# A change to a kernel

A Trainium2 kernel in Tile. Each change is traced through the code before it is run; then its result is given, and at the end why.

## The inputs

From the reference program:

~~~python
D_MODEL = 2048
BATCH = 1
SEQ = 512
DEPTH = 1
CONV_WIDTH = D_MODEL // 2
CONV_KERNEL = 31
N_HEADS = 8
HEAD_DIM = D_MODEL // (4 * N_HEADS)
V_DIM = 2 * HEAD_DIM
ATTN_WIDTH = N_HEADS * V_DIM
QK_WIDTH = 2 * N_HEADS * HEAD_DIM
Q_BLOCK = 128
NORM_EPS = 1e-6
SPLITS = (CONV_WIDTH, CONV_WIDTH, CONV_WIDTH, QK_WIDTH, QK_WIDTH, ATTN_WIDTH, ATTN_WIDTH, D_MODEL, D_MODEL)
IN_WIDTH = 3 * CONV_WIDTH + 2 * QK_WIDTH + 2 * ATTN_WIDTH + 2 * D_MODEL
kernel_name = "hybrid_conformer_conv_diff_attn_gated_merge"
_first_inputs = setup_inputs
_narrow_inputs = setup_inputs
~~~

The reference program's inputs, by name, type and shape:

~~~text
x: float32 [1, 512, 2048]
c: float32 [1, 2048]
w_ada: float32 [1, 2048, 6144]
b_ada: float32 [1, 6144]
g_pre: float32 [1, 2048]
g_post: float32 [1, 2048]
w_in: float32 [1, 2048, 11264]
conv_w: float32 [1, 31, 1024]
conv_b: float32 [1, 1024]
cn_g: float32 [1, 1024]
cn_b: float32 [1, 1024]
w_conv_out: float32 [1, 1024, 2048]
lam_q1: float32 [1, 64]
lam_k1: float32 [1, 64]
lam_q2: float32 [1, 64]
lam_k2: float32 [1, 64]
subln_g: float32 [1, 128]
w_attn_out: float32 [1, 1024, 2048]
w_o: float32 [1, 2048, 2048]
~~~

## The kernel

This version passes the check below.

~~~python
from collections import deque
from contextlib import ExitStack, nullcontext
import concourse.bass as bass
import concourse.tile as tile
from concourse import mybir
from concourse.masks import make_identity
from concourse._compat import with_exitstack
F32 = mybir.dt.float32
F32R = mybir.dt.float32r
I32 = mybir.dt.int32
AF = mybir.ActivationFunctionType
ALU = mybir.AluOpType
PSUM = bass.MemoryType.PSUM
P = 128
D = 2048
S = 512
KT = D // P
NT = S // P
CW = 1024
CK = 31
NH = 8
HD = 64
AW = 1024
EPS = 1e-6
LAM0 = 0.8 - 0.6
C_CV, C_CG, C_CZ, C_Q, C_K, C_V, C_AZ, C_MC, C_MA = (
    0, 1024, 2048, 3072, 4096, 5120, 6144, 7168, 9216)
V_BADA, V_GPRE, V_N0, V_CB, V_CNG, V_CNB, V_SUB, V_N = 0, 32, 48, 48, 56, 64, 72, 73
NPAGE = 59
NTEMP = 14
NTEMP2 = 12
PUMP = 5
BG = 0
PACE = True
PUMP2 = 3
YP = 3
NASIDE = 4
LAG = 5
SKIP = 4
RES = 8
AR = 7
ST = (3, 6, 6, 6, 13, 10)
GROUPS = ((0, 128, 16), (128, 128, 16), (256, 256, 16), (512, 256, 16), (768, 256, 16),
          (1024, 512, 12), (1536, 512, 0))
@with_exitstack
def hybrid_trunk(ctx: ExitStack, tc: tile.TileContext, x, c, w_ada, b_ada, g_pre, g_post, w_in,
                 conv_w, conv_b, cn_g, cn_b, w_conv_out, lam_q1, lam_k1, lam_q2, lam_k2,
                 subln_g, w_attn_out, w_o, out):
    nc = tc.nc
    ctx.enter_context(nc.allow_low_precision(reason="float32 operands as sums of two float32r parts"))
    x2, out2 = x[0], out[0]
    w_ada2, b_ada2 = w_ada[0], b_ada[0]
    cpool = ctx.enter_context(tc.tile_pool(name="cpool", bufs=1))
    pp = ctx.enter_context(tc.tile_pool(name="pp", bufs=NPAGE))
    sp = ctx.enter_context(tc.tile_pool(name="sp", bufs=4))
    dram = ctx.enter_context(tc.tile_pool(name="dram", bufs=1, space=bass.MemoryType.DRAM))
    front = ctx.enter_context(ExitStack())
    wp = ctx.enter_context(tc.tile_pool(name="wp", bufs=3))
    def page(name, dt=F32):
        return pp.tile([P, S], dt, tag="pg", name=name)
    ident = cpool.tile([P, P], F32, name="ident")
    make_identity(nc, ident)
    ones = cpool.tile([P, P], F32, name="ones")
    nc.vector.memset(ones, 1.0)
    dist = cpool.tile([P, S], F32, name="dist")
    disti = page("disti", I32)
    nc.gpsimd.iota(disti, pattern=[[1, S]], base=-(S - P), channel_multiplier=-1)
    nc.vector.tensor_copy(dist, disti)
    nc.gpsimd.affine_select(out=dist, in_=dist, compare_op=ALU.is_ge, fill=-1e30,
                            base=S - P, pattern=[[-1, S]], channel_multiplier=1)
    crow = cpool.tile([16, P], F32, name="crow")
    nc.sync.dma_start(out=crow, in_=c[0].rearrange("(r q) -> r q", q=P))
    xs = [[page(f"x_{t}_{j}") for j in range(4)] for t in range(NT)]
    vrow = page("vrow")
    def row_load(src, r0, n):
        nc.sync.dma_start(out=vrow[r0:r0 + n, :P], in_=src.rearrange("(r q) -> r q", q=P))
    for t in range(NT):
        for j in range(4):
            nc.sync.dma_start(out=xs[t][j], in_=x2[t * P:(t + 1) * P, j * 512:(j + 1) * 512])
        if t == 0:
            row_load(b_ada2[:2 * D], V_BADA, 32)
            row_load(g_pre[0], V_GPRE, 16)
    lamv = cpool.tile([P, 4, HD], F32, name="lamv")
    vrow2 = cpool.tile([P, P], F32, name="vrow2")
    vec = cpool.tile([P, V_N], F32, name="vec")
    cw = cpool.tile([P, CK * 8], F32, name="cw")
    cact = cpool.tile([P, KT], F32, name="cact")
    def small(n, name):
        return sp.tile([P, n], F32, tag=f"sm{n}", bufs=1 if n > 16 else 8, name=name)
    def rsqrt(z, n, name):
        y = small(n, f"{name}_y")
        t = small(n, f"{name}_t")
        yi, zi = y.bitcast(I32), z.bitcast(I32)
        nc.vector.tensor_single_scalar(yi, zi, 1, op=ALU.logical_shift_right)
        nc.vector.tensor_scalar(yi, yi, -1.0, 1597463007.0, op0=ALU.mult, op1=ALU.add)
        for _ in range(3):
            nc.vector.tensor_tensor(t, y, y, op=ALU.mult)
            nc.vector.scalar_tensor_tensor(t, t, -0.5, z, op0=ALU.mult, op1=ALU.mult)
            nc.vector.scalar_tensor_tensor(y, t, 1.5, y, op0=ALU.add, op1=ALU.mult)
        return y
    def rsqrt1(z, name):
        y, t, zh = [small(1, f"{name}_{n}") for n in "yth"]
        yi, zi = y.bitcast(I32), z.bitcast(I32)
        nc.vector.tensor_single_scalar(yi, zi, 1, op=ALU.logical_shift_right)
        nc.vector.tensor_scalar(yi, yi, -1.0, 1597463007.0, op0=ALU.mult, op1=ALU.add)
        nc.vector.tensor_scalar_mul(zh, z, -0.5)
        for _ in range(3):
            nc.vector.scalar_tensor_tensor(t, y, zh, y, op0=ALU.mult, op1=ALU.mult)
            nc.vector.scalar_tensor_tensor(y, t, 1.5, y, op0=ALU.add, op1=ALU.mult)
        return y
    def paced(instruction):
        if PACE:
            tc.stamp_issue_order_token(instruction.ins, "paced")
        return instruction
    def split(src, hi, lo, scale=None, pace=False):
        if scale is None:
            nc.scalar.copy(hi, src)
            i = nc.vector.tensor_tensor(lo, src, hi.bitcast(F32), op=ALU.subtract)
            if pace:
                paced(i)
        else:
            nc.scalar.mul(hi, src, scale)
            nc.vector.scalar_tensor_tensor(lo, src, scale, hi.bitcast(F32), op0=ALU.mult, op1=ALU.subtract)
    def wraw(src, k0, nk, c0, ncols, name):
        raw = wp.tile([P, nk, ncols], F32, tag="wr", name=f"wr_{name}")
        nc.sync.dma_start(out=raw, in_=src.rearrange("(t p) n -> p t n", p=P)[:, k0:k0 + nk, c0:c0 + ncols])
        return raw
    def wsplit(raw, name, pace=False):
        shape = list(raw.shape)
        hi = wp.tile(shape, F32R, tag="wh", name=f"wh_{name}")
        lo = wp.tile(shape, F32R, tag="wl", name=f"wl_{name}")
        split(raw, hi, lo, pace=pace)
        return hi, lo
    def mm3(ps, a, b, start, stop, more=False, order=None):
        for i, (p, q) in enumerate(((0, 0), (0, 1), (1, 0))):
            mm = nc.tensor.matmul(ps, a[p], b[q], start=start and i == 0, stop=stop and i == 2,
                                  skip_group_check=more)
            if order:
                order(mm)
        return mm
    h = [None] * KT
    part = [None] * 16
    u = [None] * 8
    def interleave(*gens):
        gens = [[g, n, 0] for g, n in gens]
        while gens:
            g = min(gens, key=lambda e: (e[2] + 1) / e[1])
            g[2] += 1
            if next(g[0], StopIteration) is StopIteration:
                gens.remove(g)
    with tc.tile_pool(name="ps0", bufs=1, space=PSUM) as ps0, tc.tile_pool(name="ap", bufs=1) as ap:
        def gbank(name):
            return ps0.tile([P, S], F32, tag="g", bufs=4, name=name)
        def mbank(name):
            return ps0.tile([P, S], F32, tag="m", bufs=4, name=name)
        cT = cpool.tile([P, KT], F32, name="cT")
        pc = mbank("pc")
        nc.tensor.transpose(pc[:, :KT], crow, ident[:16, :16])
        nc.vector.tensor_copy(cT, pc[:, :KT])
        cth = small(KT, "cth")
        nc.scalar.activation(cth, cT, AF.Tanh, scale=0.5)
        nc.vector.tensor_scalar(cth, cth, 0.5, 0.5, op0=ALU.mult, op1=ALU.add)
        nc.vector.tensor_tensor(cact, cth, cT, op=ALU.mult)
        c32 = ap.tile([P, KT, 32], F32, name="c32")
        nc.vector.memset(c32, 0.0)
        nc.vector.tensor_copy(c32[:, :, 0], cact)
        halves = ap.tile([P, 2], F32, name="halves")
        nc.vector.memset(halves, 0.0)
        nc.vector.memset(halves[:64, 0:1], 1.0)
        nc.vector.memset(halves[64:, 1:2], 1.0)
        xn = [page(f"xn_{kt}") for kt in range(KT)]
        ss = small(KT, "xss")
        diag = [None] * NT
        def squares(t):
            for j in range(4):
                sq = page(f"xsq_{t}_{j}")
                i = 4 * t + j
                if j % 2:
                    nc.vector.tensor_tensor_reduce(sq, xs[t][j], xs[t][j], scale=1.0, scalar=0.0, op0=ALU.mult,
                                                   op1=ALU.add, accum_out=ss[:, i:i + 1])
                else:
                    nc.scalar.activation(sq, xs[t][j], AF.Square, accum_out=ss[:, i:i + 1])
        def scales(t0):
            z = small(2, f"xz_{t0}")
            nc.vector.reduce_sum(z, ss[:, 4 * t0:4 * t0 + 8].rearrange("p (t j) -> p t j", j=4),
                                 axis=mybir.AxisListType.X)
            nc.vector.tensor_scalar(z, z, 1.0 / D, EPS, op0=ALU.mult, op1=ALU.add)
            r = rsqrt(z, 2, f"xr_{t0}")
            for t in (t0, t0 + 1):
                diag[t] = ap.tile([P, P], F32, name=f"diag_{t}")
                nc.vector.tensor_scalar_mul(diag[t], ident, r[:, t - t0:t - t0 + 1])
        def norm_x(j, ts):
            for t in ts:
                pt = gbank(f"pxt_{t}_{j}")
                for i in range(4):
                    nc.tensor.matmul(pt[:, i * P:(i + 1) * P], xs[t][j][:, i * P:(i + 1) * P], diag[t],
                                     start=True, stop=True)
                for i in range(4):
                    nc.scalar.copy(xn[4 * j + i][:, t * P:(t + 1) * P], pt[:, i * P:(i + 1) * P])
                yield
        pv = mbank("pv")
        nc.tensor.transpose(pv[:, :V_N0], vrow[:V_N0, :P], ident[:V_N0, :V_N0])
        nc.vector.tensor_copy(vec[:, :V_N0], pv[:, :V_N0])
        bsc1 = cpool.tile([P, KT], F32, name="bsc1")
        nc.vector.tensor_scalar_add(bsc1, vec[:, V_BADA + KT:V_BADA + 2 * KT], 1.0)
        ada_v = w_ada2.rearrange("(t p) n -> p t n", p=P)
        def ada_load(k0, nk, c0, width):
            raws = []
            for a in range(2):
                raw = ap.tile([P, nk, width], F32, tag="ar", bufs=AR, name=f"ada_{a}_{c0}_{k0}")
                nc.sync.dma_start(out=raw, in_=ada_v[:, k0:k0 + nk, a * D + c0:a * D + c0 + width])
                raws.append(raw)
            return raws
        def ada(c0, width, npe):
            nk, nb, kb = 1024 // width, width // P, c0 // P
            pm = mbank(f"pm_{c0}")
            pa = mbank(f"pa_{c0}") if npe else None
            acc = [page(f"acc{a}_{c0}") for a in range(2)] if npe < KT else None
            n = 0
            for k0 in range(0, KT, nk):
                raws = ada_load(k0, nk, c0, width)
                for kk in range(k0, k0 + nk):
                    on_pe = (kk + 1) * npe // KT > kk * npe // KT
                    for a in range(2):
                        raw = raws[a][:, kk - k0, :]
                        if on_pe:
                            m = 2 * a + n % 2
                            nc.tensor.matmul(pa[32 * m:32 * m + 32, :width], c32[:, kk, :], raw,
                                             start=n < 2, stop=n >= npe - 2)
                        elif kk - n == 0:
                            nc.vector.tensor_scalar_mul(acc[a][:, :width], raw, cact[:, kk:kk + 1])
                        else:
                            nc.vector.scalar_tensor_tensor(acc[a][:, :width], raw, cact[:, kk:kk + 1],
                                                           acc[a][:, :width], op0=ALU.mult, op1=ALU.add)
                    n += on_pe
                yield
            if npe:
                accp = page(f"accp_{c0}")
                nc.vector.tensor_copy(accp[:, :width], pa[:, :width])
            for b in range(nb):
                bs = slice(b * P, (b + 1) * P)
                if npe == KT:
                    nc.tensor.matmul(pm[:, 2 * b:2 * b + 2], accp[:, bs], halves, start=True, stop=True)
                    continue
                for a in range(2):
                    col = pm[:, 2 * b + a:2 * b + a + 1]
                    if npe:
                        nc.tensor.matmul(col, accp[:, bs], halves[:, a:a + 1], start=True, stop=False)
                    nc.tensor.matmul(col, acc[a][:, bs], ones[:, :1], start=not npe, stop=True)
            sh = small(4, f"sh_{c0}")
            scl = small(4, f"scl_{c0}")
            pmv = pm[:, :2 * nb].rearrange("p (b a) -> p a b", a=2)
            nc.vector.tensor_tensor(sh[:, :nb], pmv[:, 0], vec[:, V_BADA + kb:V_BADA + kb + nb], op=ALU.add)
            nc.vector.tensor_tensor(scl[:, :nb], pmv[:, 1], bsc1[:, kb:kb + nb], op=ALU.add)
            nc.vector.tensor_tensor(scl[:, :nb], scl[:, :nb], vec[:, V_GPRE + kb:V_GPRE + kb + nb], op=ALU.mult)
            yield
            for b in range(nb):
                k = kb + b
                hf = page(f"hf_{k}")
                nc.scalar.activation(hf, xn[k], AF.Identity, scale=scl[:, b:b + 1], bias=sh[:, b:b + 1])
                hi, lo = page(f"hh_{k}", F32R), page(f"hl_{k}", F32R)
                split(hf, hi, lo)
                h[k] = (hi, lo)
            yield
        early = {}
        last_mm = [None]
        def conv_wsplit(q0, wk, g, nf, a, c0):
            raw = wraw(w_in[0], q0, wk, c0 + g * nf * P, nf * P, f"c_{q0}_{g}_{a}")
            return wsplit(raw, f"c_{q0}_{g}_{a}")
        def conv_gemm(k0, nk):
            first, last = k0 == 0, k0 + nk == KT
            wk = min(nk, 4)
            nf = min(4, 8 // wk)
            for g in range(8 // nf):
                for a, c0 in ((0, C_CV), (1, C_CG)):
                    ps = [gbank(f"pc_{k0}_{g}_{a}_{f}") for f in range(nf)]
                    for q0 in range(k0, k0 + nk, wk):
                        key = (q0, g, a)
                        whi, wlo = early.pop(key) if key in early else conv_wsplit(q0, wk, g, nf, a, c0)
                        for f in range(nf):
                            fs = slice(f * P, (f + 1) * P)
                            for k in range(wk):
                                last_mm[0] = mm3(ps[f], (whi[:, k, fs], wlo[:, k, fs]), h[q0 + k],
                                                 q0 + k == k0, q0 + k == k0 + nk - 1)
                    for f in range(nf):
                        i = a * 8 + g * nf + f
                        if first:
                            part[i] = page(f"part_{i}")
                            nc.scalar.copy(part[i], ps[f])
                        else:
                            nc.vector.tensor_tensor(part[i], ps[f], part[i], op=ALU.add)
                    yield
                if last:
                    for f in range(nf):
                        i = g * nf + f
                        th = part[8 + i]
                        nc.scalar.activation(th, th, AF.Tanh, scale=0.5)
                        u[i] = page(f"u_{i}")
                        nc.vector.scalar_tensor_tensor(u[i], th, 1.0, part[i], op0=ALU.add, op1=ALU.mult)
        with tc.manual_schedule(engines={mybir.EngineType.PE, mybir.EngineType.Activation, mybir.EngineType.DVE}):
            squares(0)
            squares(1)
            scales(0)
            squares(2)
            interleave((norm_x(0, (0, 1)), 1))
            squares(3)
            scales(2)
            interleave((norm_x(1, (0, 1)), 1))
            group = ada(*GROUPS[0])
            for _ in range(2):
                next(group)
            interleave((norm_x(0, (2, 3)), 1))
            next(group)
            early[0, 0, 0] = conv_wsplit(0, 1, 0, 4, 0, C_CV)
            interleave((group, 1))
        for g, a, c0 in ((0, 1, C_CG), (1, 0, C_CV)):
            early[0, g, a] = conv_wsplit(0, 1, g, 4, a, c0)
        rest = [norm_x(j, ts) for j, ts in ((1, (2, 3)), (2, range(4)), (3, range(4)))]
        rest = (None for g in rest for _ in g)
        for i, (c0, width, _) in enumerate(GROUPS[:-1]):
            k0, nk = c0 // P, width // P
            conv, group = conv_gemm(k0, nk), ada(*GROUPS[i + 1])
            if i == 0:
                next(group)
                next(conv)
                with tc.issue_after(last_mm[0].ins):
                    next(group)
            interleave((conv, 8 if nk == 4 else 4), (group, ST[i]), *([(rest, 8)] if i == 0 else []))
        for src, r0, n in ((conv_b[0], V_CB, 8), (cn_g[0], V_CNG, 8), (cn_b[0], V_CNB, 8), (subln_g[0], V_SUB, 1)):
            nc.sync.dma_start(out=vrow2[r0 - V_N0:r0 - V_N0 + n], in_=src.rearrange("(r q) -> r q", q=P))
        cwrow = page("cwrow")
        cw_v = conv_w[0].rearrange("j (t q) -> (j t) q", q=P)
        for a in range(2):
            nc.sync.dma_start(out=cwrow[:124, a * P:(a + 1) * P], in_=cw_v[a * 124:(a + 1) * 124])
        for i, src in enumerate((lam_q1, lam_k1, lam_q2, lam_k2)):
            nc.sync.dma_start(out=lamv[:, i, :], in_=src[0].partition_broadcast(P))
        pv = mbank("pv2")
        nv = V_N - V_N0
        nc.tensor.transpose(pv[:, :nv], vrow2[:nv], ident[:nv, :nv])
        nc.vector.tensor_copy(vec[:, V_N0:], pv[:, :nv])
        pcw = mbank("pcw")
        for a in range(2):
            nc.tensor.transpose(pcw[:, a * 124:(a + 1) * 124], cwrow[:124, a * P:(a + 1) * P], ident[:124, :124])
        nc.vector.tensor_scalar_mul(cw, pcw[:, :CK * 8], 0.5)
        interleave((conv_gemm(KT - 4, 4), 8))
    ps1 = ctx.enter_context(tc.tile_pool(name="ps1", bufs=1, space=PSUM))
    mp = front.enter_context(tc.tile_pool(name="mp", bufs=1))
    scratch = {}
    def spill(key, g):
        scratch[key] = dram.tile([P, S], F32, name=f"scratch_{key}")
        nc.sync.dma_start(out=scratch[key], in_=g)
    def fetch(key, g):
        nc.sync.dma_start(out=g, in_=scratch[key])
    def temp(name, dt=F32):
        return mp.tile([P, S], dt, tag="tmp", bufs=NTEMP, name=name)
    def bank(tag, bufs, name):
        return ps1.tile([P, S], F32, tag=tag, bufs=bufs, name=name)
    def gemm2(src, c0, rhs, nk, name):
        ps = [bank("g", 4, f"pg_{name}_{f}") for f in range(2)]
        for p0 in range(0, nk, 8):
            raw = wraw(src, p0, 8, c0, 256, f"{name}_{p0}")
            for q0 in (p0, p0 + 4):
                whi, wlo = wsplit(raw[:, q0 - p0:q0 - p0 + 4, :], f"{name}_{q0}", True)
                pump(rate[0])
                for k in range(4):
                    for f in range(2):
                        fs = slice(f * P, (f + 1) * P)
                        mm3(ps[f], (whi[:, k, fs], wlo[:, k, fs]), rhs[q0 + k], q0 + k == 0, q0 + k == nk - 1)
        return ps
    lt = small(HD, "lt")
    le = small(2, "le")
    for i in range(2):
        nc.vector.tensor_tensor(lt, lamv[:, 2 * i, :], lamv[:, 2 * i + 1, :], op=ALU.mult)
        nc.vector.reduce_sum(le[:, i:i + 1], lt, axis=mybir.AxisListType.X)
    nc.scalar.activation(le, le, AF.Exp)
    nlam = cpool.tile([P, 1], F32, name="nlam")
    nc.vector.tensor_tensor(nlam, le[:, 1:2], le[:, 0:1], op=ALU.subtract)
    nc.vector.tensor_scalar_add(nlam, nlam, -LAM0)
    gsub = cpool.tile([P, 1], F32, name="gsub")
    nc.vector.tensor_scalar_mul(gsub, vec[:, V_SUB:V_SUB + 1], 0.5 * (1.0 - LAM0))
    cvo = [None] * 8
    work = deque()
    rate = [PUMP]
    def pump(n=None):
        with tc.high_priority(offset=-BG) if BG else nullcontext():
            while n != 0 and work:
                step = next(work[0], StopIteration)
                if step is StopIteration:
                    work.popleft()
                elif n is not None:
                    n -= 1
                    if step:
                        break
    def conv_taps():
        for t0 in range(0, 8, 2):
            for j in range(CK - 1, -1, -1):
                s = CK - 1 - j
                for t in (t0, t0 + 1):
                    wj = cw[:, j * 8 + t:j * 8 + t + 1]
                    if s == 0:
                        cvo[t] = page(f"cacc_{t}")
                        paced(nc.vector.tensor_scalar(cvo[t], u[t], wj, vec[:, V_CB + t:V_CB + t + 1],
                                                      op0=ALU.mult, op1=ALU.add))
                    else:
                        paced(nc.vector.scalar_tensor_tensor(cvo[t][:, s:], u[t][:, :S - s], wj, cvo[t][:, s:],
                                                             op0=ALU.mult, op1=ALU.add))
                    yield
            for t in (t0, t0 + 1):
                spill(f"cv{t}", cvo[t])
            if t0 == 0:
                csum = page("csum")
                paced(nc.vector.tensor_tensor(csum, cvo[0], cvo[1], op=ALU.add))
                csums.append(csum)
            else:
                for t in (t0, t0 + 1):
                    paced(nc.vector.tensor_tensor(csum, csum, cvo[t], op=ALU.add))
    csums = []
    work.append(conv_taps())
    vt = [None] * 2
    def values(half):
        ps = [bank("g", 4, f"pv_{half}_{t}") for t in range(NT)]
        for p0 in range(0, KT, 4):
            raw = wraw(w_in[0], p0, 4, C_V + half * 512, 512, f"v_{half}_{p0}")
            for q0 in (p0, p0 + 2):
                whi, wlo = wsplit(raw[:, q0 - p0:q0 - p0 + 2, :], f"v_{half}_{q0}", True)
                pump(rate[0])
                for k in range(2):
                    hh, hl = h[q0 + k]
                    for t in range(NT):
                        ts = slice(t * P, (t + 1) * P)
                        mm3(ps[t], (hh[:, ts], hl[:, ts]), (whi[:, k, :], wlo[:, k, :]),
                            q0 + k == 0, q0 + k == KT - 1)
        vt[half] = []
        for t in range(NT):
            g = page(f"v_{half}_{t}")
            nc.scalar.copy(g, ps[t])
            vt[half].append(g)
    def head(hd, qT, kT):
        bias = temp(f"bias_{hd}")
        nc.vector.tensor_scalar_mul(bias, dist, 2.0 ** -(hd + 1))
        sums = small(8, f"sums_{hd}")
        po = bank("o", 1, f"po_{hd}")
        vv = vt[hd // 4]
        es = slice((hd % 4) * P, (hd % 4 + 1) * P)
        for i in range(NT):
            n = (i + 1) * P
            e = []
            for m in range(2):
                pr = slice(m * HD, (m + 1) * HD)
                sc = bank("s", 2, f"sc_{hd}_{i}_{m}")
                nc.tensor.matmul(sc[:, :n], qT[pr, i * P:(i + 1) * P], kT[pr, :n], start=True, stop=True)
                t = temp(f"t_{hd}_{i}_{m}")
                mx = small(1, f"mx_{hd}_{i}_{m}")
                nc.vector.tensor_tensor_reduce(t[:, :n], sc[:, :n], bias[:, S - n:], scale=-1.0, scalar=3e38,
                                               op0=ALU.add, op1=ALU.min, accum_out=mx)
                nc.scalar.activation(t[:, :n], t[:, :n], AF.Exp, bias=mx, scale=-1.0,
                                     accum_out=sums[:, m * 4 + i:m * 4 + i + 1])
                e.append(t)
            rc = small(1, f"rc_{hd}_{i}")
            nc.vector.reciprocal(rc, sums[:, 4 + i:5 + i])
            nc.vector.scalar_tensor_tensor(rc, rc, nlam, sums[:, i:i + 1], op0=ALU.mult, op1=ALU.mult)
            nc.vector.scalar_tensor_tensor(e[0][:, :n], e[1][:, :n], rc, e[0][:, :n], op0=ALU.mult, op1=ALU.add)
            pt = bank("t", 1, f"pt_{hd}_{i}")
            for j in range(i + 1):
                nc.tensor.transpose(pt[:, j * P:(j + 1) * P], e[0][:, j * P:(j + 1) * P], ident)
            gt = temp(f"gt_{hd}_{i}")
            nc.scalar.copy(gt[:, :n], pt[:, :n])
            for j in range(i + 1):
                nc.tensor.matmul(po[:, i * P:(i + 1) * P], gt[:, j * P:(j + 1) * P], vv[j][:, es],
                                 start=(j == 0), stop=(j == i))
        ss = small(4, f"oss_{hd}")
        sq = temp(f"osq_{hd}")
        for i in range(NT):
            nc.scalar.activation(sq[:, i * P:(i + 1) * P], po[:, i * P:(i + 1) * P], AF.Square,
                                 accum_out=ss[:, i:i + 1])
        z = small(4, f"oz_{hd}")
        nc.vector.scalar_tensor_tensor(z, sums[:, :4], EPS, sums[:, :4], op0=ALU.mult, op1=ALU.mult)
        nc.vector.scalar_tensor_tensor(z, ss, 1.0 / P, z, op0=ALU.mult, op1=ALU.add)
        r = rsqrt(z, 4, f"or_{hd}")
        on = temp(f"on_{hd}")
        nc.vector.tensor_tensor(on.rearrange("p (i e) -> p i e", e=P), po.rearrange("p (i e) -> p i e", e=P),
                                r.unsqueeze(2).to_broadcast([P, NT, P]), op=ALU.mult)
        pt = bank("t", 1, f"pot_{hd}")
        for i in range(NT):
            nc.tensor.transpose(pt[:, i * P:(i + 1) * P], on[:, i * P:(i + 1) * P], ident)
        oT = temp(f"oT_{hd}")
        nc.scalar.activation(oT, pt, AF.Identity, scale=gsub)
        spill(f"o{hd}", oT)
    for pair in range(4):
        if pair % 2 == 0:
            values(pair // 2)
        pq = gemm2(w_in[0], C_Q + pair * 256, h, KT, f"q{pair}")
        qs, ks = [], []
        for f in range(2):
            g = temp(f"qT_{pair}_{f}")
            nc.scalar.mul(g, pq[f], HD ** -0.5)
            qs.append(g)
        pk = gemm2(w_in[0], C_K + pair * 256, h, KT, f"k{pair}")
        for f in range(2):
            g = temp(f"kT_{pair}_{f}")
            nc.scalar.copy(g, pk[f])
            ks.append(g)
        for f in range(2):
            head(pair * 2 + f, qs[f], ks[f])
    H2 = S // 2
    KH = KT // 2
    T23, T4 = [None] * KH, [None] * KH
    t1s = [temp(f"t1_{i}") for i in range(KH // 2)]
    def block_sums():
        for _ in range(SKIP):
            yield
        for k in range(KH):
            half = slice(k % 2 * H2, (k % 2 + 1) * H2)
            f1, f2 = temp(f"hf1_{k}"), temp(f"hf2_{k}")
            for g, (hi, lo) in ((f1, h[k]), (f2, h[k + KH])):
                paced(nc.vector.tensor_tensor(g, hi.bitcast(F32), lo.bitcast(F32), op=ALU.add))
            t1 = t1s[k // 2][:, half]
            t23 = f1
            if k % 2 == 0:
                t4 = temp(f"t4_{k}")
            yield
            paced(nc.vector.tensor_tensor(t1, f1[:, :H2], f1[:, H2:], op=ALU.subtract))
            paced(nc.vector.tensor_tensor(t23[:, H2:], f1[:, H2:], f2[:, H2:], op=ALU.subtract))
            yield
            paced(nc.vector.tensor_tensor(t23[:, :H2], f2[:, H2:], t1, op=ALU.add))
            paced(nc.vector.tensor_tensor(t4[:, half], f2[:, :H2], t23[:, :H2], op=ALU.subtract))
            hi, lo = page(f"t23h_{k}", F32R), page(f"t23l_{k}", F32R)
            split(t23, hi, lo, pace=True)
            T23[k] = (hi, lo)
            yield
            if k % 2:
                hi, lo = page(f"t4h_{k}", F32R), page(f"t4l_{k}", F32R)
                split(t4, hi, lo, pace=True)
                for i in range(2):
                    T4[k - 1 + i] = (hi[:, i * H2:(i + 1) * H2], lo[:, i * H2:(i + 1) * H2])
                yield
    for pair in range(4):
        if pair == 1:
            work.append(block_sums())
            rate[0] = PUMP2
        pa = gemm2(w_in[0], C_AZ + pair * 256, h, KT, f"az{pair}")
        if pair == 3:
            pump()
            for k in range(KH):
                t1 = t1s[k // 2][:, k % 2 * H2:(k % 2 + 1) * H2]
                split(t1, h[k][0][:, H2:], h[k][1][:, H2:])
        for f in range(2):
            hd = 2 * pair + f
            g = (page if pair == 3 else temp)(f"sz_{hd}")
            nc.scalar.activation(g, pa[f], AF.Tanh, scale=0.5)
            nc.vector.scalar_tensor_tensor(g, g, 1.0, pa[f], op0=ALU.add, op1=ALU.mult)
            spill(f"az{hd}", g)
    B11 = [(hi[:, :H2], lo[:, :H2]) for hi, lo in h[:KH]]
    T1 = [(hi[:, H2:], lo[:, H2:]) for hi, lo in h[:KH]]
    T2 = [(hi[:, :H2], lo[:, :H2]) for hi, lo in T23]
    T3 = [(hi[:, H2:], lo[:, H2:]) for hi, lo in T23]
    B21 = [(hi[:, :H2], lo[:, :H2]) for hi, lo in h[KH:]]
    B22 = [(hi[:, H2:], lo[:, H2:]) for hi, lo in h[KH:]]
    front.close()
    mp = ctx.enter_context(tc.tile_pool(name="mq", bufs=1))
    def temp(name, dt=F32):
        return mp.tile([P, S], dt, tag="tmp", bufs=NTEMP2, name=name)
    BANKS = {"g": 4, "s": 2, "t": 1, "o": 1}
    def gbank(name, tag="g"):
        return bank(tag, BANKS[tag], name)
    def ordered(instruction):
        tc.stamp_issue_order_token(instruction.ins, "gates")
    def gemm_blocks(src, c0, name):
        r1 = wraw(src, 0, KH, c0, 256, f"{name}_1")
        r2 = wraw(src, KH, KH, c0, 256, f"{name}_2")
        a11, a21 = r1[:, :, :P], r1[:, :, P:]
        a12, a22 = r2[:, :, :P], r2[:, :, P:]
        def tsum(i):
            return mp.tile([P, KH, P], F32, tag="ws", bufs=2, name=f"ws_{name}_{i}")
        def prod(ps, w, b, first):
            hi, lo = w
            for k in range(KH):
                mm3(ps[:, :H2], (hi[:, k, :], lo[:, k, :]), b[k], first and k == 0, k == KH - 1, not first, ordered)
            pump(rate[0])
        z, xx, y = [gbank(f"{n}_{name}", tag) for n, tag in (("z", "g"), ("x", "s"), ("y", "g"))]
        s1, s2 = tsum(1), tsum(2)
        ta, tb = temp(f"ta_{name}"), temp(f"tb_{name}")
        q1, u2 = ta[:, :H2], ta[:, H2:]
        w11 = wsplit(a11, f"{name}_a11")
        nc.vector.tensor_tensor(s1, a21, a22, op=ALU.add)
        nc.vector.tensor_tensor(s2, s1, a11, op=ALU.add)
        prod(z, w11, B11, True)
        nc.scalar.copy(q1, z[:, :H2])
        ws2 = wsplit(s2, f"{name}_s2")
        prod(xx, ws2, T2, True)
        nc.vector.tensor_tensor(u2, q1, xx[:, :H2], op=ALU.subtract)
        ws1 = wsplit(s1, f"{name}_s1")
        prod(y, ws1, T1, True)
        nc.vector.tensor_tensor(tb[:, H2:], q1, y[:, :H2], op=ALU.add)
        nc.vector.tensor_tensor(a21, a11, a21, op=ALU.add)
        ws3 = wsplit(a21, f"{name}_s3")
        prod(xx, ws3, T3, False)
        nc.vector.tensor_tensor(tb[:, H2:], xx[:, :H2], tb[:, H2:], op=ALU.subtract)
        w12 = wsplit(a12, f"{name}_a12")
        prod(z, w12, B21, False)
        w22 = wsplit(a22, f"{name}_a22")
        prod(xx, w22, T4, False)
        nc.vector.tensor_tensor(tb[:, :H2], xx[:, :H2], q1, op=ALU.subtract)
        nc.vector.tensor_tensor(s2, s2, a12, op=ALU.add)
        ws4 = wsplit(s2, f"{name}_s4")
        prod(y, ws4, B22, False)
        nc.vector.tensor_tensor(u2, u2, y[:, :H2], op=ALU.add)
        return z, ta, tb
    def silu2(i, z, ta, tb):
        g0, g1 = temp(f"g0_{i}"), temp(f"g1_{i}")
        nc.scalar.activation(g0[:, :H2], z[:, :H2], AF.Tanh, scale=0.5)
        nc.scalar.activation(g0[:, H2:], ta[:, H2:], AF.Tanh, scale=0.5)
        nc.scalar.activation(g1, tb, AF.Tanh, scale=0.5)
        nc.vector.scalar_tensor_tensor(g0[:, :H2], g0[:, :H2], 1.0, z[:, :H2], op0=ALU.add, op1=ALU.mult)
        nc.vector.scalar_tensor_tensor(g0[:, H2:], g0[:, H2:], 1.0, ta[:, H2:], op0=ALU.add, op1=ALU.mult)
        nc.vector.scalar_tensor_tensor(g1, g1, 1.0, tb, op0=ALU.add, op1=ALU.mult)
        return g0, g1
    hg = small(8, "hg")
    hb = small(8, "hb")
    nc.vector.tensor_scalar_mul(hg, vec[:, V_CNG:V_CNG + 8], 0.5)
    nc.vector.tensor_scalar_mul(hb, vec[:, V_CNB:V_CNB + 8], 0.5)
    def conv_stats():
        csum = csums[0]
        pmean = gbank("pmean", "t")
        ordered(nc.tensor.matmul(pmean, ones, csum, start=True, stop=True))
        for _ in range(LAG):
            yield True
        mean = page("cmean")
        nc.scalar.mul(mean, pmean, 1.0 / CW)
        g = [None] * 8
        def load(key, t):
            if t < 8:
                g[t] = temp(f"{key}_{t}")
                fetch(f"{key}{t}", g[t])
        load("cv", 0)
        yield True
        acc = page("cvar")
        for t in range(8):
            load("cv", t + 1)
            nc.vector.tensor_tensor(g[t], g[t], mean, op=ALU.subtract)
            spill(f"cd{t}", g[t])
            if t == 0:
                nc.scalar.activation(acc, g[t], AF.Square)
                yield
            else:
                sq = temp(f"cv_sq{t}")
                nc.scalar.activation(sq, g[t], AF.Square)
                yield
                nc.vector.tensor_tensor(acc, acc, sq, op=ALU.add)
                yield
        yield True
        pvar = gbank("pvar", "o")
        for i in range(NT):
            ordered(nc.tensor.matmul(pvar[:, i:i + 1], acc[:, i * P:(i + 1) * P], ones[:, :1], start=True, stop=True))
        for _ in range(LAG):
            yield True
        z = small(4, "cz")
        nc.vector.tensor_scalar(z, pvar[:, :4], 1.0 / CW, EPS, op0=ALU.mult, op1=ALU.add)
        yield True
        r = rsqrt(z, 4, "cr")
        yield True
        prs = gbank("prs", "t")
        for i in range(NT):
            rb = mp.tile([P, P], F32, tag="rb", bufs=2, name=f"rb_{i}")
            nc.vector.tensor_scalar_mul(rb, ones, r[:, i:i + 1])
            ordered(nc.tensor.matmul(prs[:, i * P:(i + 1) * P], rb, ident, start=True, stop=True))
        for _ in range(LAG):
            yield True
        rs = page("crs")
        nc.scalar.copy(rs, prs)
        crs.append(rs)
    crs = []
    rate[0] = 1
    work.append(conv_stats())
    for pair in range(4):
        gs = silu2(pair, *gemm_blocks(w_in[0], C_CZ + pair * 256, f"cz{pair}"))
        for f in range(2):
            spill(f"cz{2 * pair + f}", gs[f])
    for c0, name in ((C_MA, "ma"), (C_MC, "mc")):
        for j in range(8):
            z, ta, tb = gemm_blocks(w_in[0], c0 + j * 256, f"{name}{j}")
            g0, g1 = temp(f"{name}0_{j}"), temp(f"{name}1_{j}")
            nc.scalar.activation(g0[:, :H2], z[:, :H2], AF.Tanh, scale=0.5)
            nc.scalar.activation(g0[:, H2:], ta[:, H2:], AF.Tanh, scale=0.5)
            nc.scalar.activation(g1, tb, AF.Tanh, scale=0.5)
            spill(f"{name}{2 * j}", g0)
            spill(f"{name}{2 * j + 1}", g1)
            if name == "ma":
                o, az = temp(f"o_{j}"), temp(f"az_{j}")
                fetch(f"o{j}", o)
                fetch(f"az{j}", az)
                nc.vector.tensor_tensor(o, o, az, op=ALU.mult)
                hi, lo = temp(f"oh_{j}", F32R), temp(f"ol_{j}", F32R)
                split(o, hi, lo)
                spill(f"yah{j}", hi.bitcast(F32))
                spill(f"yal{j}", lo.bitcast(F32))
    pump()
    def gemm_y(src, c0, rhs, name):
        ps = [gbank(f"py_{name}_{f}") for f in range(2)]
        raw = wraw(src, 0, 8, c0, 256, name)
        for q0 in (0, 4):
            whi, wlo = wsplit(raw[:, q0:q0 + 4, :], f"{name}_{q0}")
            for k in range(4):
                for f in range(2):
                    fs = slice(f * P, (f + 1) * P)
                    mm3(ps[f], (whi[:, k, fs], wlo[:, k, fs]), rhs[q0 + k], q0 + k == 0, q0 + k == 7)
        return ps
    def conv_norm():
        rs = crs[0]
        cd = []
        for t in range(8):
            cd.append(page(f"cd_{t}"))
            fetch(f"cd{t}", cd[t])
        for t in range(8):
            g = cd[t]
            tz, th = temp(f"tz_{t}"), temp(f"cth_{t}")
            fetch(f"cz{t}", tz)
            nc.vector.tensor_tensor(g, g, rs, op=ALU.mult)
            nc.scalar.activation(th, g, AF.Tanh, scale=hg[:, t:t + 1], bias=hb[:, t:t + 1])
            yield
            nc.scalar.activation(g, g, AF.Identity, scale=vec[:, V_CNG + t:V_CNG + t + 1],
                                 bias=vec[:, V_CNB + t:V_CNB + t + 1])
            nc.vector.scalar_tensor_tensor(g, th, 1.0, g, op0=ALU.add, op1=ALU.mult)
            yield
            nc.vector.tensor_tensor(g, g, tz, op=ALU.mult)
            hi, lo = page(f"ych_{t}", F32R), page(f"ycl_{t}", F32R)
            split(g, hi, lo, 0.25)
            yc.append((hi, lo))
            yield
    mg, ya, yc = [], [], []
    for k in range(8):
        hi, lo = page(f"yah_{k}", F32R), page(f"yal_{k}", F32R)
        fetch(f"yah{k}", hi.bitcast(F32))
        fetch(f"yal{k}", lo.bitcast(F32))
        ya.append((hi, lo))
    work.append(conv_norm())
    gg = []
    def gate(n):
        bg = temp(f"bg_{n}")
        nc.sync.dma_start(out=bg, in_=b_ada2[2 * D + n * 512:2 * D + (n + 1) * 512].partition_broadcast(P))
        gp = page(f"gg_{n}")
        nc.sync.dma_start(out=gp, in_=g_post[0][n * 512:(n + 1) * 512].partition_broadcast(P))
        acc = page(f"accg_{n}")
        for k0 in range(0, KT, 2):
            raw = mp.tile([P, 2, S], F32, tag="ws", bufs=2, name=f"adag_{n}_{k0}")
            nc.sync.dma_start(out=raw, in_=ada_v[:, k0:k0 + 2, 2 * D + n * 512:2 * D + (n + 1) * 512])
            for k in range(2):
                s1 = cact[:, k0 + k:k0 + k + 1]
                if k0 + k == 0:
                    nc.vector.tensor_scalar_mul(acc, raw[:, k, :], s1)
                else:
                    nc.vector.scalar_tensor_tensor(acc, raw[:, k, :], s1, acc, op0=ALU.mult, op1=ALU.add)
            yield
        pgt = gbank(f"pgt_{n}", "gt"[n % 2])
        nc.tensor.matmul(pgt, ones, acc, start=True, stop=True)
        nc.vector.tensor_tensor(bg, pgt, bg, op=ALU.add)
        nc.vector.tensor_tensor(gp, gp, bg, op=ALU.mult)
        gg.append(gp)
    for j in range(8):
        py = gemm_y(w_attn_out[0], j * 256, ya, f"ya{j}")
        for f in range(2):
            k = 2 * j + f
            g = page(f"mg_{k}")
            fetch(f"ma{k}", g)
            nc.vector.scalar_tensor_tensor(g, g, 1.0, py[f], op0=ALU.add, op1=ALU.mult)
            mg.append(g)
        pump(YP)
    pump()
    mgs = []
    work.append(gate(0))
    for j in range(8):
        py = gemm_y(w_conv_out[0], j * 256, yc, f"yc{j}")
        for f in range(2):
            k = 2 * j + f
            g = temp(f"ga_{k}")
            fetch(f"mc{k}", g)
            nc.vector.scalar_tensor_tensor(g, g, 1.0, py[f], op0=ALU.add, op1=ALU.mult)
            nc.vector.tensor_tensor(g, mg[k], g, op=ALU.add)
            hi, lo = page(f"mh_{k}", F32R), page(f"ml_{k}", F32R)
            split(g, hi, lo)
            mgs.append((hi, lo))
        pump(1)
    pump()
    fss = small(16, "fss")
    og = [[None] * 4 for _ in range(NT)]
    def out_evac(n, t, ps):
        sq = temp(f"fsq_{n}_{t}")
        nc.scalar.activation(sq, ps, AF.Square, accum_out=fss[:, 4 * t + n:4 * t + n + 1])
        og[t][n] = page(f"og_{n}_{t}")
        nc.vector.tensor_tensor(og[t][n], ps, gg[n], op=ALU.mult)
    def out_mm(ps, t, k, w):
        mh, ml = mgs[k]
        ts = slice(t * P, (t + 1) * P)
        mm3(ps, (mh[:, ts], ml[:, ts]), w, k == 0, k == KT - 1)
    res = []
    zp = small(4, "fzp")
    for n in range(4):
        if n < 3:
            work.append(gate(n + 1))
        ps = [gbank(f"pw_{n}_{t}", ("gggg", "ssto")[n % 2][t]) for t in range(NT)]
        for q0 in range(0, KT, 4):
            raw = wraw(w_o[0], q0, 4, n * 512, 512, f"o_{n}_{q0}")
            for q1 in (0, 2):
                k0 = q0 + q1
                if n == 3 and k0 >= KT - RES:
                    for k in range(q1, q1 + 2):
                        hi, lo = page(f"woh_{q0 + k}", F32R), temp(f"wol_{q0 + k}", F32R)
                        split(raw[:, k, :], hi, lo)
                        res.append((q0 + k, (hi, lo)))
                    continue
                whi, wlo = wsplit(raw[:, q1:q1 + 2, :], f"o_{n}_{k0}")
                pump(1)
                for k in range(2):
                    for t in range(NT):
                        out_mm(ps[t], t, k0 + k, (whi[:, k, :], wlo[:, k, :]))
        pump()
        if n < 3:
            for t in range(NT):
                out_evac(n, t, ps[t])
    nc.vector.reduce_sum(zp, fss.rearrange("p (t n) -> p t n", n=4)[:, :, :3], axis=mybir.AxisListType.X)
    nc.vector.tensor_scalar(zp, zp, 1.0 / D, 4.0 * EPS, op0=ALU.mult, op1=ALU.add)
    for t in range(NT):
        for k, w in res:
            out_mm(ps[t], t, k, w)
        out_evac(3, t, ps[t])
        xr = wp.tile([P, 4, 512], F32, tag="wr", name=f"xr_{t}")
        nc.sync.dma_start(out=xr.rearrange("p k n -> p (k n)"), in_=x2[t * P:(t + 1) * P, :])
        z = small(1, f"fz_{t}")
        nc.vector.scalar_tensor_tensor(z, fss[:, 4 * t + 3:4 * t + 4], 1.0 / D, zp[:, t:t + 1],
                                       op0=ALU.mult, op1=ALU.add)
        r = rsqrt1(z, f"fr_{t}")
        for a, b in ((0, 2), (2, 3), (3, 4)) if t == NT - 1 else ((0, 4),):
            for n in range(a, b):
                g = xr[:, n, :]
                nc.vector.scalar_tensor_tensor(g, og[t][n], r, g, op0=ALU.mult, op1=ALU.add)
            nc.sync.dma_start(out=out2[t * P:(t + 1) * P, a * 512:b * 512],
                              in_=xr[:, a:b, :].rearrange("p k n -> p (k n)"))
_INS = ['x', 'c', 'w_ada', 'b_ada', 'g_pre', 'g_post', 'w_in', 'conv_w', 'conv_b', 'cn_g', 'cn_b',
        'w_conv_out', 'lam_q1', 'lam_k1', 'lam_q2', 'lam_k2', 'subln_g', 'w_attn_out', 'w_o']
_OUTS = [((1, 512, 2048), 'float32')]
def kernel(**inputs):
    import numpy as _np
    import concourse.bacc as _bacc
    import concourse.tile as _tile
    from concourse import mybir as _mybir
    from concourse.bass_utils import run_bass_kernel_spmd as _run
    nc = _bacc.Bacc("TRN2", target_bir_lowering=False, num_devices=1)
    arrays, args = {}, []
    for name in _INS:
        a = _np.ascontiguousarray(inputs[name])
        arrays[f"in_{name}_dram"] = a
        args.append(nc.dram_tensor(f"in_{name}_dram", a.shape, _mybir.dt.from_np(a.dtype), kind="ExternalInput").ap())
    for i, (shape, dtype) in enumerate(_OUTS):
        dt = _mybir.dt.from_np(_np.dtype(dtype))
        args.append(nc.dram_tensor(f"out_{i}_dram", shape, dt, kind="ExternalOutput").ap())
    with _tile.TileContext(nc) as tc:
        hybrid_trunk(tc, *args)
    r = _run(nc, [arrays], core_ids=[0])
    got = tuple(r.results[0][f"out_{i}_dram"] for i in range(len(_OUTS)))
    return got[0]
~~~

## The check

Each version is built for the chip and then run in the instruction-level simulator with its race detector on. The run must end, and the outputs must be finite and agree with the reference within bounds. A version can fail by a data race, a semaphore race, a deadlock, NaN or inf, wrong values, a read of memory that it has not written, or a refusal by the build. The simulator fills memory that was never written with NaN and refuses most reads of bytes that still belong to an earlier tile. Tile gives a tile its slot at its first write; tiles of one tag take their slots in the order in which the code first writes them, while other ready work may be reordered; a deadlock over slots is found when the kernel is built. The race detector takes semaphore waits and drains, with what follows from them, as order. Queue order serves between TensorE's matmuls and transposes, except in the row-tile case below; on another engine it does not order a compute instruction's write after an earlier compute instruction's read, whatever the distance. It also counts as data races, when nothing orders them, two engines on one PSUM bank and 32-partition quadrant, reads included; two matmuls from different row tiles of one tiling mode into one bank and quadrant; and two Pool instructions in which different Q7 cores both read or both write the same 16 partitions, the cores being counted from each operand's start partition. A wait on an engine's compute instruction covers its earlier compute instructions. Most reads of SBUF or PSUM bytes last written under another tensor's name are refused, padding included.

## Change 1, to the kernel above

~~~diff
--- before.py
+++ after.py
@@ -40,8 +40,8 @@
 RES = 8
 AR = 7
 ST = (3, 6, 6, 6, 13, 10)
-GROUPS = ((0, 128, 16), (128, 128, 16), (256, 256, 16), (512, 256, 16), (768, 256, 16),
-          (1024, 512, 12), (1536, 512, 0))
+GROUPS = ((0, 128, None), (128, 128, None), (256, 256, 8), (512, 256, 7), (768, 256, 6),
+          (1024, 512, 5), (1536, 512, 5))
 @with_exitstack
 def hybrid_trunk(ctx: ExitStack, tc: tile.TileContext, x, c, w_ada, b_ada, g_pre, g_post, w_in,
                  conv_w, conv_b, cn_g, cn_b, w_conv_out, lam_q1, lam_k1, lam_q2, lam_k2,
@@ -168,9 +168,15 @@
         nc.vector.memset(halves, 0.0)
         nc.vector.memset(halves[:64, 0:1], 1.0)
         nc.vector.memset(halves[64:, 1:2], 1.0)
+        quarters = ap.tile([64, 2], F32, name="quarters")
+        nc.vector.memset(quarters, 0.0)
+        nc.vector.memset(quarters[:32, 0:1], 1.0)
+        nc.vector.memset(quarters[32:, 1:2], 1.0)
+        first = ap.tile([P, 32], F32, name="first")
+        nc.vector.memset(first, 0.0)
+        nc.vector.memset(first[:, 0:1], 1.0)
         xn = [page(f"xn_{kt}") for kt in range(KT)]
         ss = small(KT, "xss")
-        diag = [None] * NT
         def squares(t):
             for j in range(4):
                 sq = page(f"xsq_{t}_{j}")
@@ -186,15 +192,17 @@
                                  axis=mybir.AxisListType.X)
             nc.vector.tensor_scalar(z, z, 1.0 / D, EPS, op0=ALU.mult, op1=ALU.add)
             r = rsqrt(z, 2, f"xr_{t0}")
-            for t in (t0, t0 + 1):
-                diag[t] = ap.tile([P, P], F32, name=f"diag_{t}")
-                nc.vector.tensor_scalar_mul(diag[t], ident, r[:, t - t0:t - t0 + 1])
+            for j in range(4):
+                for t in (t0, t0 + 1):
+                    if j % 2:
+                        nc.scalar.mul(xs[t][j], xs[t][j], r[:, t - t0:t - t0 + 1])
+                    else:
+                        nc.vector.tensor_scalar_mul(xs[t][j], xs[t][j], r[:, t - t0:t - t0 + 1])
         def norm_x(j, ts):
             for t in ts:
                 pt = gbank(f"pxt_{t}_{j}")
                 for i in range(4):
-                    nc.tensor.matmul(pt[:, i * P:(i + 1) * P], xs[t][j][:, i * P:(i + 1) * P], diag[t],
-                                     start=True, stop=True)
+                    nc.tensor.transpose(pt[:, i * P:(i + 1) * P], xs[t][j][:, i * P:(i + 1) * P], ident)
                 for i in range(4):
                     nc.scalar.copy(xn[4 * j + i][:, t * P:(t + 1) * P], pt[:, i * P:(i + 1) * P])
                 yield
@@ -211,42 +219,37 @@
                 nc.sync.dma_start(out=raw, in_=ada_v[:, k0:k0 + nk, a * D + c0:a * D + c0 + width])
                 raws.append(raw)
             return raws
-        def ada(c0, width, npe):
+        def ada(c0, width, nv):
             nk, nb, kb = 1024 // width, width // P, c0 // P
             pm = mbank(f"pm_{c0}")
-            pa = mbank(f"pa_{c0}") if npe else None
-            acc = [page(f"acc{a}_{c0}") for a in range(2)] if npe < KT else None
-            n = 0
+            pa = mbank(f"pa_{c0}")
+            if nv is not None:
+                acc = [page(f"acc{a}_{c0}") for a in range(2)]
             for k0 in range(0, KT, nk):
                 raws = ada_load(k0, nk, c0, width)
                 for kk in range(k0, k0 + nk):
-                    on_pe = (kk + 1) * npe // KT > kk * npe // KT
                     for a in range(2):
                         raw = raws[a][:, kk - k0, :]
-                        if on_pe:
-                            m = 2 * a + n % 2
+                        if nv is None:
+                            m = 2 * a + kk % 2
                             nc.tensor.matmul(pa[32 * m:32 * m + 32, :width], c32[:, kk, :], raw,
-                                             start=n < 2, stop=n >= npe - 2)
-                        elif kk - n == 0:
+                                             start=kk < 2, stop=kk >= KT - 2)
+                        elif kk == 0:
                             nc.vector.tensor_scalar_mul(acc[a][:, :width], raw, cact[:, kk:kk + 1])
                         else:
-                            nc.vector.scalar_tensor_tensor(acc[a][:, :width], raw, cact[:, kk:kk + 1],
-                                                           acc[a][:, :width], op0=ALU.mult, op1=ALU.add)
-                    n += on_pe
+                            eng = nc.vector if kk < nv else nc.gpsimd
+                            eng.scalar_tensor_tensor(acc[a][:, :width], raw, cact[:, kk:kk + 1],
+                                                     acc[a][:, :width], op0=ALU.mult, op1=ALU.add)
                 yield
-            if npe:
-                accp = page(f"accp_{c0}")
-                nc.vector.tensor_copy(accp[:, :width], pa[:, :width])
+            rows, select = (P, halves) if nv is None else (64, quarters)
+            if nv is not None:
+                for a in range(2):
+                    nc.tensor.matmul(pa[32 * a:32 * a + 32, :width], first, acc[a][:, :width], start=True, stop=True)
+            accp = page(f"accp_{c0}")
+            nc.vector.tensor_copy(accp[:rows, :width], pa[:rows, :width])
             for b in range(nb):
                 bs = slice(b * P, (b + 1) * P)
-                if npe == KT:
-                    nc.tensor.matmul(pm[:, 2 * b:2 * b + 2], accp[:, bs], halves, start=True, stop=True)
-                    continue
-                for a in range(2):
-                    col = pm[:, 2 * b + a:2 * b + a + 1]
-                    if npe:
-                        nc.tensor.matmul(col, accp[:, bs], halves[:, a:a + 1], start=True, stop=False)
-                    nc.tensor.matmul(col, acc[a][:, bs], ones[:, :1], start=not npe, stop=True)
+                nc.tensor.matmul(pm[:, 2 * b:2 * b + 2], accp[:rows, bs], select, start=True, stop=True)
             sh = small(4, f"sh_{c0}")
             scl = small(4, f"scl_{c0}")
             pmv = pm[:, :2 * nb].rearrange("p (b a) -> p a b", a=2)
~~~

### Trace

1. Hunks in order.
 - `GROUPS`: third field becomes `None` for two groups and 8, 7, 6, 5, 5 for the others.
 - `quarters` [64,2] and `first` [P,32] are added in pool `ap`; the four `diag_t` tiles go.
 - `scales`: `xs[t][j]` is scaled in place, odd j on ScalarE and even j on VectorE.
 - `norm_x`: the matmul against `diag` becomes a transpose against `ident`, into tag "g".
 - `ada`: the parameter is `nv`; `pa` (tag "m") always exists; `acc` pages exist for numeric groups; accumulation is split between VectorE and GpSimd; a fold through `first` and `quarters` into `pm` is added.

2. Names. Does `first` collide? `conv_gemm` binds `first, last = k0 == 0, ...` in its own scope, and `prod` has a parameter `first`. Neither rebinds the tile that `ada` closes over. `nv = V_N - V_N0` is assigned later in the outer body, but `ada(c0, width, nv)` has its own parameter. `diag` has no reader left.

3. Memsets. `quarters` is zeroed over 64 rows, then rows 0–31 of column 0 and rows 32–63 of column 1 become 1. `first` is zeros with column 0 set to ones. Both are full before a read. In bytes per partition, `ap` gains 8 + 128 before padding and drops 4 × 512, so space does not grow.

4. In-place scaling. `squares(t)` reads `xs[t][j]` on ScalarE for even j and VectorE for odd j; `scales` writes even j on VectorE and odd j on ScalarE. The write is thus always on the other engine from the square. Is that write after read ordered? Both are accesses to one tile, and Tile records such dependencies and emits the cross-engine waits. The data also chain: r comes from `reduce_sum` over `ss[:, 4*t0:4*t0+8]`, which all eight squares wrote.

 `nc.scalar.mul(xs, xs, r[:, ...])` has a per-partition [P,1] scale; the Trainium skill's ScalarE page allows scale as such a pointer operand. The slice is 1 wide, fp32, in SBUF.

5. Does the fixed order in `manual_schedule` cycle? ScalarE runs squares(0), squares(1), the four odd multiplies, squares(2), copies. VectorE runs its squares, the reduction, `rsqrt`, its even scales, squares(2). ScalarE's multiplies wait for `rsqrt`, which waits only for earlier squares. TensorE's `norm_x(0, (0, 1))` waits for the scales, and the ScalarE copies wait for TensorE. Every wait points to earlier code. `scales(2)` likewise follows squares(3), and `norm_x(0, (2, 3))` comes after it.

 Tag sm2: each `scales` writes z, y and t, so six tiles fit in 8 slots.

6. Transpose values. `matmul(xs, diag)` gave the transposed x times r on the output column. Now rows are scaled by r and transposed: the same x[t,k]·r[t]. All operands are [128,128] fp32, and the output is a 128-column slice of one fp32 bank. The rest of `norm_x` runs outside the manual block on tiles already scaled for t = 0..3. The square reads unscaled x, since each t is squared before its `scales`.

7. `ada` with `nv` None, width 128: nk = 8, two chunks. kk = 0: m = 0 and 2, start. kk = 1: m = 1 and 3, start. kk = 7: m = 1 and 3, accumulate. kk = 14, 15: stop. Each quadrant sees one start, and zero regions are per quadrant. The copy takes all 128 rows, and `halves` sums rows 0–63 and 64–127. The yields are 2 + 1 + 1, matching the `next` calls in the manual block.

8. Numeric group, c0 = 256, width 256, `nv` = 8: nk = 4. kk = 0 writes `acc[a][:, :256]` by `tensor_scalar_mul`. kk = 1..7 accumulate on VectorE, kk = 8..15 on GpSimd. For c0 = 1536, `nv` = 5, nk = 2: chunk kk = 4, 5 hands over in the middle, so raws from one tile go first to VectorE and then to GpSimd. The acc chain passes through one tile, hence a Tile wait at kk = 5.

 Is the instruction legal on GpSimd? All operands (raw, `cact`, acc) are in SBUF and fp32, so the PSUM ban does not bite. Whether the builder accepts `scalar_tensor_tensor` there is not stated; the Trainium skill does not say. That remains a risk.

9. Pool core races. Instruction kk = 9 reads and writes what kk = 8 wrote. Every operand starts at partition 0 over 128 partitions, so core k touches only 16k..16k+15 in both; different cores never share a group. The skill's GPSIMD warning concerns partitions another core wrote, which does not occur. Same-tile hazards on acc are tracked by Tile in any case. The a = 0 and a = 1 accs are separate pages.

10. Slots of "ar": 7, two per chunk. A slot returns after its VectorE or GpSimd readers. GpSimd waits on acc from VectorE and on a load; neither waits on a later load. DMAs come from `nc.sync`, so Pool's new load does not hold their descriptors. No cycle.

11. The fold. `matmul(pa[32a:32a+32, :width], first, acc[a])`: K = 128, M = 32, N ≤ 512 fp32, one bank. Row 32a receives the sum over partitions, the other 31 rows 0 (finite times zero). For a = 0 and 1 the quadrants differ and the row tile is the same, so neither start flag nor collision rule is hit. `accp[:64, :width]` is copied; rows 64–127 stay unwritten. Are they read? `accp[:rows, bs]` with rows = 64, no.

 Then `pm[:, 2b:2b+2]` = accp[:64].T @ `quarters`: K = 64, both operands start at 0, M = 128, N = 2. Column 0 takes rows 0–31 (shift), column 1 rows 32–63 (scale), matching `pmv` with a innermost. Repeated starts clear bits only, and nothing accumulates later. All matmuls into this `pm` share row position 0.

12. Tag "m": `pa` then `pm` per group, 4 slots; group 1536 gains one bank. `accp` frees `pa`, and the `sh`/`scl` reads free `pm`, so `pv2` and `pcw` follow without a cycle.

13. Pages, 59. Groups 256–768 add two accs; the last adds `accp`. While group 256 runs (i = 1), `rest` has finished and the 16 xs are free: xn 14, parts 16, h 4, accs 2, well under. For i = 5: h 24, parts 16, xn 4, accs 2, accp 1 = 47, plus at most four hf and eight new h = 59, with accs, accp and xn released as they are read. First writes need the earlier accesses of the slot to finish.

 At i = 0, at most: xs 16, xn 16, parts 16, h 2, accp and hf with two h: 54.

14. Weighing. Arithmetic, banks, slots and page counts all close. The riskiest new access is the GpSimd accumulate into `acc`, handed over from VectorE; it closes on one tile `acc[a][:, :width]` with equal start partitions. The open remainder is builder acceptance of that Pool instruction, then fp32 rounding, which the fp32 sums keep small. The forecast is a pass.

Verdict before the run: it passes the check (chance of passing: 80 in 100).

### Result

The version was refused by the build.

~~~text
ValueError: I-718: Engine Pool is invalid for TensorScalarPtr instruction. Must be DVE. A scalar_tensor_tensor runs only on the Vector engine (DVE), and the compiler refuses the program. Use nc.vector.scalar_tensor_tensor
  line 860, in kernel: hybrid_trunk(tc, *args)
  line 331, in hybrid_trunk: interleave((conv, 8 if nk == 4 else 4), (group, ST[i]), *([(rest, 8)] if i == 0 else []))
  line 149, in interleave: if next(g[0], StopIteration) is StopIteration:
  line 241, in ada: eng.scalar_tensor_tensor(acc[a][:, :width], raw, cact[:, kk:kk + 1],
~~~

## Trying a fix

The build refuses the `scalar_tensor_tensor` that `ada` sends to Pool: the message admits that instruction only on DVE. Step 8 left exactly this open. `eng = nc.vector if kk < nv else nc.gpsimd` picks Pool from kk = `nv` on, first at kk = 8 of group 256, reached from the `interleave` of the groups loop; the same line serves groups 512 to 1536. A repair can keep the later chunks on GpSimd while forming the product and the sum in instructions that Pool takes. Two `tensor_tensor` calls do so: a multiply by the broadcast `cact` column, in place in `raw`, then an add into `acc[a]`. A pointer scalar in `tensor_scalar` might meet the same instruction class, so the broadcast tensor operand is preferred. No other `nc.gpsimd` arithmetic in `ada` needs mending.

~~~diff
--- before.py
+++ after.py
@@ -238,7 +238,11 @@
                             nc.vector.tensor_scalar_mul(acc[a][:, :width], raw, cact[:, kk:kk + 1])
                         else:
-                            eng = nc.vector if kk < nv else nc.gpsimd
-                            eng.scalar_tensor_tensor(acc[a][:, :width], raw, cact[:, kk:kk + 1],
-                                                     acc[a][:, :width], op0=ALU.mult, op1=ALU.add)
+                            if kk < nv:
+                                nc.vector.scalar_tensor_tensor(acc[a][:, :width], raw, cact[:, kk:kk + 1],
+                                                               acc[a][:, :width], op0=ALU.mult, op1=ALU.add)
+                            else:
+                                nc.gpsimd.tensor_tensor(raw, raw, cact[:, kk:kk + 1].to_broadcast([P, width]),
+                                                        op=ALU.mult)
+                                nc.gpsimd.tensor_tensor(acc[a][:, :width], acc[a][:, :width], raw, op=ALU.add)
                 yield
             rows, select = (P, halves) if nv is None else (64, quarters)
~~~

Pool now gets only `tensor_tensor` with fp32 SBUF operands, all starting at partition 0, so its cores keep to their own partitions. Each `raw` slice has one reader, and its slot returns after the add; no new tile or page appears. The new risks are the zero-step broadcast of a [P, 1] slice on Pool, and a page or bank fault in the changed groups that the build refusal hid. A pass is likely. Chance of passing: 83 in 100.

The patched version passed the check.

The run confirms the patch as a whole; the patched version was not run on a chip. It cures the fault: kk from `nv` on stays on GpSimd. It gives up the single fused instruction and overwrites `raw`. The forecast's "Each `raw` slice has one reader" is false for those slices: the multiply and then the add read them. Whether a pointer scalar in `tensor_scalar` builds on Pool was not run.

## Why change 1 failed

The rule that decides the case comes from the build message: a `scalar_tensor_tensor` belongs to the Vector engine, whatever memory, dtype and start partition its operands have. Before the change each such call in `ada` was written on `nc.vector`, and the other share of the kk steps went to TensorE through `c32`, so the choice of engine never reached GpSimd.

On a chip. The build refuses this version, so no program exists and nothing reaches a chip.

The trace in hindsight. Step 8 went wrong in its weighing. It reached the place and wrote "Whether the builder accepts `scalar_tensor_tensor` there is not stated", then left it as "a risk". Step 14 still forecast a pass, and the verdict put it at 80 in 100. What step 8 tested was operand memory and dtype: "All operands (raw, `cact`, acc) are in SBUF and fp32". That rules out the PSUM ban but does not show that Pool has the instruction.

The printed code gave a warning: every `scalar_tensor_tensor` in the passing kernel is on `nc.vector`, and its printed Pool calls are `iota` and `affine_select`. That does not prove a refusal, but it should have lowered the odds. A form with better support was at hand: the Trainium skill's GPSIMD page describes a tensor-tensor add on that engine, and the patched version builds with `tensor_tensor` for both the multiply and the add.

Step 9 reasoned about core races of an instruction that could not be built; its point that all operands start at partition 0 carries over to the two Pool instructions of the patched version. The counts rechecked hold: at most 59 and 54 pages in step 13, and the hand-over at kk = 5 in step 8. The run of the patched version showed no second fault.

To carry over. When a change moves an instruction to another engine, check that this engine has that very instruction, apart from whether its operands are legal. `scalar_tensor_tensor` builds on the Vector engine only.
